# Transformer forward pass: three attention kinds, LRU mixing, dilated attention, feed-forward

A Trainium2 kernel in raw Bass, and a series of changes to it. Each change is traced through the code, then its result is given.

`plan` lays out one list, `STEPS`, of dense weight blocks, drains, attention tiles and recurrence steps, and TensorE, ScalarE and VectorE each walk that list in order. Dense products accumulate in PSUM banks and are split by ScalarE and VectorE into a high and a low part, so that a product of the parts keeps more precision. In the three kinds of `KINDS`, `scores` multiplies `q_dup` and `q_low` by `k_hl`, ScalarE and VectorE turn the scores into weights in `probs`, TensorE transposes these, and `values` multiplies the transposed weights by the value tiles. Nothing is ordered automatically: each PSUM bank has a `bank_full` and a `bank_free` semaphore whose targets `plan` counts in advance, and further semaphores such as `s_qk_high`, `s_p_high` and `s_pv_done` order the SBUF buffers. `ready` gathers the waits that hold TensorE until the queries and keys of an attention are in place.

## The inputs

The reference program's inputs, by name, type and shape:

~~~text
x: float32 [1, 512, 1024]
w_in: float32 [2, 1024, 6152]
forget_bias: float32 [2, 8]
diff_lambda: float32 [2, 4, 64]
diff_subln: float32 [2, 128]
w_out: float32 [2, 1536, 1024]
pre_norm: float32 [2, 1024]
post_norm: float32 [2, 1024]
positions_2: int32 [1, 512]
pre_mix_norm_2: float32 [1, 1024]
w_in_2: float32 [1, 1024, 8704]
conv_w_2: float32 [1, 4, 1024]
conv_b_2: float32 [1, 1024]
w_rg_2: float32 [1, 16, 64, 64]
b_rg_2: float32 [1, 1024]
w_ig_2: float32 [1, 16, 64, 64]
b_ig_2: float32 [1, 1024]
lru_lambda_2: float32 [1, 1024]
w_lru_proj_2: float32 [1, 1024, 1024]
w_attn_proj_2: float32 [1, 512, 1024]
w_out_2: float32 [1, 1024, 1024]
post_mix_norm_2: float32 [1, 1024]
pre_ffn_norm_2: float32 [1, 1024]
w_ffn_gate_2: float32 [1, 1024, 2816]
w_ffn_up_2: float32 [1, 1024, 2816]
w_ffn_down_2: float32 [1, 2816, 1024]
post_ffn_norm_2: float32 [1, 1024]
~~~

## The kernel

This version passes the check below. Parts that the changes do not touch are left out, as marked.

~~~python
import math
import numpy as np
import concourse.bass as bass
from concourse import mybir
S, D, P = 512, 1024, 128
TT, DC = S // P, D // P
DEPTH, HD = 2, 64
KINDS = ("diff", "sb", "fox")
ROT1, ROT2 = 16, 32
H2, G2 = 4, 3
D_FF = 2816
FC = D_FF // P
NEG = -1e30
EPS = 1e-6
BC = 2
COLS = 512
RING = 4
LAM_INIT = [0.8 - 0.6 * math.exp(-0.3 * l) for l in range(DEPTH)]
HEADS_AT = {"diff": (10, 13, 16, 18), "sb": (11, 13, 16, 18), "fox": (12, 14, 16, 18), "dil": (8, 13, 17, 18)}
ATT_STEPS = 19
NORM_CHUNKS = (range(DC // 2), range(DC // 2, DC))
LRU_EARLY = 7
S0, S1, BT, BO = 4, 5, 6, 7
MASKS = ("causal", "strict", "chunk", "prev", "mod4d", "mod4", "mod16d", "mod16")
def plan():
    groups, steps, blocks = [], [], []
    def dense(tag, rows, orient, **more):
        g = dict(tag=tag, n=rows // BC, orient=orient, index=len(groups), first=len(blocks), **more)
        groups.append(g)
        out = []
        for k in range(g["n"]):
            out.append(("block", len(blocks), len(groups) - 1, k, (0, 1, 2, 3)))
            blocks.append((len(groups) - 1, k))
        out.append(("drain", len(groups) - 1))
        return out
    def weave(segments, others):
        out, at = [], 0
        for dense_steps, upto in segments:
            rest = [half for st in dense_steps
                    for half in ([st[:4] + ((0, 1),), st[:4] + ((2, 3),)] if st[0] == "block" else [st])]
            n, seen = sum(st[0] == "block" for st in rest), 0
            for i, other in enumerate(others[at:upto]):
                while rest and (seen < math.ceil(n * (i + 1) / (upto - at)) or rest[0][0] != "block"):
                    seen += rest[0][0] == "block"
                    out.append(rest.pop(0))
                out.append(other)
            out += rest
            at = upto
        return out
    def tile_by_tile(dense_steps):
        *rest, one, two, drain = dense_steps
        return rest + [blk[:4] + ((j,),) for j in range(4) for blk in (one, two)] + [drain]
    def attention(l, kind):
        return [("att", l, kind, n, part) for n in range(ATT_STEPS) for part in range(2)]
    def project(tag, l, ki, m=0):
        turn = KINDS[ki] == "diff" and tag == "qk"
        out = dense(tag, DC, "tok" if turn or tag == "v" else "feat", l=l, kind=KINDS[ki], ki=ki, m=m)
        return out + ([("rope", len(groups) - 1)] if turn else [])
    def output(l, ki):
        return [st for m in range(2) for st in dense("o", 4, "tok", l=l, kind=KINDS[ki], ki=ki, m=m)]
    for l in range(DEPTH):
# ... lines 62 to 67 left out
        for ki, kind in enumerate(KINDS):
            more = ki + 1 < len(KINDS)
            done = 2 * HEADS_AT[kind][0]
            if ki == 0:
                parts = [(project("g", l, 0) + project("v", l, 1), done)]
            else:
                parts = [(output(l, ki - 1) + project("qk", l, ki, 1), 15), (project("g", l, ki), done)]
            parts.append((project("qk", l, ki + 1, 0) if more else [], 2 * ATT_STEPS))
            steps += weave(parts, attention(l, kind))
            if ki == 1:
                steps += project("v", l, 2)
        steps.append(("xback", l))
        steps += tile_by_tile(output(l, len(KINDS) - 1))
        steps.append(("post", l))
    steps.append(("norm", 2))
    steps.append(("spill", 2))
    for m in range(2):
        steps += dense("xr", DC, "feat", m=m)
    between = []
    for tag in ("gr", "gate"):
        for m in range(2):
            between += dense(tag, DC, "feat", m=m, which=0)
    lru = [("lru", part, c) for part in ("decide", "decay", "scale", "scan") for c in range(DC)]
    parts = [[], []]
    for st in between:
        n = sum(x[0] == "block" for x in parts[0])
        parts[bool(parts[1]) or (n == LRU_EARLY and st[0] == "block")].append(st)
    steps += weave([(parts[0], DC), (parts[1], len(lru))], lru)
    for m in range(2):
        steps += dense("mix", DC, "feat", m=m, which=0)
    steps.append(("angles",))
    for g in range(G2):
        for tag in ("q2", "k2"):
            steps += dense(tag, DC, "tok", g=g)
            steps += [("rope", len(groups) - 1)]
        steps += dense("v2", DC, "tok", g=g)
# ... lines 104 to 130 left out
    def take(key, bank, signal=True):
        use[key] = (bank, used[bank], full[bank] + 1 if signal else None)
        used[bank] += 1
        full[bank] += 1 if signal else 0
    marks, count = {}, {}
    def mark(name, key):
        count[name] = count.get(name, 0) + 1
        marks[name, key] = count[name]
    for st in steps:
# ... lines 140 to 160 left out
        elif st[0] == "att":
# ... lines 162 to 185 left out
                    maps += 1
                take(("O", l, kind, value), BO, signal=False)
                if kind == "diff":
                    mark("rms", (l, kind, value))
            if n in HEADS_AT[kind] and part == 1:
                p = HEADS_AT[kind].index(n)
                take(("Y", l, kind, p), BT)
                mark("y_high", (l, kind, p))
                mark("y_low", (l, kind, p))
    return steps, groups, blocks, use, marks
def unit_maps(kind):
    return range(3 if kind == "dil" else 2)
def value_maps(kind):
    return {"diff": range(1), "dil": range(3)}.get(kind, range(2))
STEPS, GROUPS, BLOCKS, USE, MARKS = plan()
NB = len(BLOCKS)
def build(nc, x, wstream, w_ff, f_bias, lam_vec, subln, gains, post_gains, masks, ident_in, sel_in, rope1, positions,
          inv_freq, conv_w, conv_b, w_gates, b_gates, lru_lambda, x_spill, out):
    f32, f32r, bf16, i32 = mybir.dt.float32, mybir.dt.float32r, mybir.dt.bfloat16, mybir.dt.int32
    ALU, ACT, AX = mybir.AluOpType, mybir.ActivationFunctionType, mybir.AxisListType
    cursor = [(nc.sbuf_base + 63) // 64 * 64]
    def at(name, shape, dt, offset=None):
        size = int(np.prod(shape[1:])) * mybir.dt.size(dt)
        if offset is None:
            offset = cursor[0]
            cursor[0] += (size + 63) // 64 * 64
        return nc.alloc_sbuf_tensor_at(name, list(shape), dt, offset=offset)
# ... lines 213 to 248 left out
    PAD = 4
# ... lines 250 to 286 left out
    bank = [nc.alloc_psum_tensor(f"bank{i}", [P, S], f32) for i in range(8)]
    s_high_done = nc.alloc_semaphore("high_done")
    s_low_done = nc.alloc_semaphore("low_done")
    s_block_used = nc.alloc_semaphore("block_used")
    s_consts = nc.alloc_semaphore("consts")
    s_first = nc.alloc_semaphore("first")
    s_dve_step = nc.alloc_semaphore("dve_step")
    s_act_step = nc.alloc_semaphore("act_step")
    s_rows_max = nc.alloc_semaphore("rows_max")
    s_sticks = nc.alloc_semaphore("sticks")
    s_qk_high = nc.alloc_semaphore("qk_high")
    s_v_high = nc.alloc_semaphore("v_high")
    s_p_high = nc.alloc_semaphore("p_high")
    s_soft = nc.alloc_semaphore("soft")
    s_pv_done = nc.alloc_semaphore("pv_done")
    s_rms = nc.alloc_semaphore("rms")
    s_y_high = nc.alloc_semaphore("y_high")
    s_y_low = nc.alloc_semaphore("y_low")
    x_in = [nc.alloc_semaphore(f"x_in{t}") for t in range(TT)]
    s_x_new = nc.alloc_semaphore("x_new")
    s_h_scale = nc.alloc_semaphore("h_scale")
    s_h_rows = nc.alloc_semaphore("h_rows")
    s_norm_high = nc.alloc_semaphore("norm_high")
    s_gain_in = nc.alloc_semaphore("gain_in")
    s_roped = nc.alloc_semaphore("roped")
    s_ff_split = nc.alloc_semaphore("ff_split")
    s_ff_log = nc.alloc_semaphore("ff_log")
    s_ck_ready = nc.alloc_semaphore("ck_ready")
    s_lam_dots = nc.alloc_semaphore("lam_dots")
    s_lam_exp = nc.alloc_semaphore("lam_exp")
    s_spilled = nc.alloc_semaphore("spilled")
    s_wg_in = nc.alloc_semaphore("wg_in")
    s_conv_done = nc.alloc_semaphore("conv_done")
    s_ix_done = nc.alloc_semaphore("ix_done")
    s_exp_done = nc.alloc_semaphore("exp_done")
    s_am_done = nc.alloc_semaphore("am_done")
    s_mult_done = nc.alloc_semaphore("mult_done")
    s_lru_val = nc.alloc_semaphore("lru_val")
    s_lru_high = nc.alloc_semaphore("lru_high")
    s_lru_low = nc.alloc_semaphore("lru_low")
    s_lam_log = nc.alloc_semaphore("lam_log")
    s_lam8_ready = nc.alloc_semaphore("lam8_ready")
    s_ang_ready = nc.alloc_semaphore("ang_ready")
    s_sin_done = nc.alloc_semaphore("sin_done")
    s_mix_high = nc.alloc_semaphore("mix_high")
    s_mix_low = nc.alloc_semaphore("mix_low")
    s_hid_val = nc.alloc_semaphore("hid_val")
    s_hid_high = nc.alloc_semaphore("hid_high")
    s_hid_low = nc.alloc_semaphore("hid_low")
    s_x_back = nc.alloc_semaphore("x_back")
    s_stored = nc.alloc_semaphore("stored")
    s_y_scale = nc.alloc_semaphore("y_scale")
    s_setup = nc.alloc_semaphore("setup")
    loaded = [nc.alloc_semaphore(f"loaded{i}") for i in range(RING)]
    bank_full = [nc.alloc_semaphore(f"bank_full{i}") for i in range(8)]
    bank_free = [nc.alloc_semaphore(f"bank_free{i}") for i in range(8)]
    def full(key):
        return bank_full[USE[key][0]], USE[key][2]
    def drained(key):
        return bank_free[USE[key][0]], USE[key][1] + 1
    def earlier(key):
        return bank_free[USE[key][0]], USE[key][1]
    def tile_full(g, j):
        if j < 3:
            return full(("dense", g, j))
        return s_block_used, GROUPS[g]["first"] + GROUPS[g]["n"]
    def bank_of(key):
        return bank[USE[key][0]]
    def freed(key):
        return bank_free[USE[key][0]]
    def filled(key):
        return bank_full[USE[key][0]]
    def group(tag, **m):
        return next(g for g in GROUPS if g["tag"] == tag and all(g.get(k) == v for k, v in m.items()))
    def group_drained(g):
        return [drained(("dense", g["index"], j)) for j in range(4)]
    def group_turned(g):
        return [drained(("rope", g["index"], j)) for j in range(4)]
    def geometry(kind, a, i):
        first = max(i - 1, 0) if kind == "dil" and a == 0 else 0
        return first, i + 1 - first
    def mask_of(kind, a, i, kb):
        if kind == "dil":
            if a == 0:
                return "causal" if kb == i else "prev"
            return ("mod4", "mod16")[a - 1] + ("d" if kb == i else "")
        return {"diff": "chunk", "sb": "strict", "fox": "causal"}[kind] if kb == i else None
    def p_slot(kind, n, a):
        return (n % 2) * (3 if kind == "dil" else 2) + a
    def operand(g):
        if g["tag"] == "o" or (g["tag"] == "mix" and g["which"] == 1):
            return y_hl
        if g["tag"] == "mix":
            return lru_hl
        return hid_hl if g["tag"] == "down" else act_hl
    LAST = [group("o", l=l, ki=len(KINDS) - 1, m=1)["index"] for l in range(DEPTH)]
    LAST += [group("o2", m=1)["index"], group("down", m=1)["index"]]
    AFTER_NORM = {("qk", 0, 0, 0): 0, ("qk", 1, 0, 0): 1, ("xr", 0, 0, 0): 2, ("ffn", 0, 0, 0): 3}
# ... lines 385 to 391 left out
    def prev_kind(l, kind):
        order = [(i, k) for i in range(DEPTH) for k in KINDS]
        return order[order.index((l, kind)) - 1]
    def norm_blocks(i):
        n = 0
        for st in STEPS:
            if st[:2] == ("norm", i):
                return n
            n += st[0] == "block" and st[4][-1] == 3
    def o_end(l, kind):
        order = [(i, k) for i in range(DEPTH) for k in KINDS] + [(2, "dil")]
        pl, pk = order[order.index((l, kind)) - 1]
        g = group("o", l=pl, kind=pk, m=1)
        return g["first"] + g["n"]
    def ready(pe, l, kind, m=0):
# ... lines 407 to 409 left out
                    pe.wait_ge(*done_tile)
                for done_tile in group_turned(group("k2", g=g)):
                    pe.wait_ge(*done_tile)
            return
        for done_tile in (group_turned if kind == "diff" else group_drained)(group("qk", l=l, kind=kind, m=m)):
            pe.wait_ge(*done_tile)
        if kind == "fox":
            pe.wait_ge(s_ck_ready, l + 1)
    def values_ready(pe, l, kind):
        for v in ([group("v2", g=g) for g in range(G2)] if kind == "dil" else [group("v", l=l, kind=kind)]):
            for done_tile in group_drained(v):
                pe.wait_ge(*done_tile)
    FIRST = [(ident, ident_in), (g_pre, gains)]
    CONSTS = [(mask_b, masks), (sel, sel_in), (wff, w_ff),
              (fb, f_bias), (lv, lam_vec), (sub_g, subln), (rope_1, rope1), (posi, positions),
              (invf, inv_freq), (cw, conv_w), (cb, conv_b), (bg, b_gates), (lam8[:, 0], lru_lambda)]
    def whole(t):
        return t if isinstance(t, bass.AP) else t[tuple(slice(None) for _ in t.shape)]
    with nc.Block() as block:
# ... lines 429 to 466 left out
        def _(pe):
# ... lines 468 to 476 left out
            def product(b, gi, k, tiles):
                g = GROUPS[gi]
                A, w = operand(g), w_hl[:, b % RING]
                if tiles[0] == 0:
# ... lines 481 to 483 left out
                    if g["tag"] == "mix":
                        if g["which"] == 0:
                            pe.wait_ge(s_lru_low, last)
                        else:
                            pe.wait_ge(*drained(("Y", 2, "dil", last - 1)))
                    if g["tag"] == "o2":
                        pe.wait_ge(s_mix_low, last)
                    if g["tag"] == "down":
                        pe.wait_ge(s_hid_low, last)
                if tiles[0] == 0 and (g["tag"], g.get("l", 0), g.get("ki", 0), g.get("m", 0)) in AFTER_NORM:
                    for c in range(k * BC, (k + 1) * BC):
                        pe.wait_ge(*drained(("norm", AFTER_NORM[g["tag"], g.get("l", 0), g.get("ki", 0), g.get("m", 0)], c)))
                if tiles[0] == 0:
                    pe.wait_ge(s_low_done, b + 1)
# ... lines 498 to 506 left out
                                   (A[:, c, 0, as_], A[:, c, 1, as_]), feat,
                                   start=(c == 0), stop=(c == g["n"] * BC - 1))
                    if k == g["n"] - 1 and j < 3:
                        mm.then_inc(filled(("dense", gi, j)), 1)
                if tiles[-1] == 3:
                    mm.then_inc(s_block_used, 1)
            def norm_turn(i, part):
                for c in NORM_CHUNKS[part]:
                    if earlier(("norm", i, c))[1] > 0:
                        pe.wait_ge(*earlier(("norm", i, c)))
                for t in range(TT):
                    if part == 0:
                        pe.wait_ge(s_h_rows, i * TT + t + 1)
                    for c in NORM_CHUNKS[part]:
                        tr = pe.matmul(bank_of(("norm", i, c))[:, t * P:(t + 1) * P], x_res[:, t, c * P:(c + 1) * P],
                                       diag[:, t, :], start=True, stop=True)
                        if t == TT - 1:
                            tr.then_inc(filled(("norm", i, c)), 1)
# ... lines 525 to 533 left out
            def rope_turn(gi, nth):
                pe.wait_ge(s_roped, nth)
                if nth == 1:
                    pe.wait_ge(s_first, 16 * len(FIRST))
                for j in range(4):
                    if earlier(("rope", gi, j))[1] > 0:
                        pe.wait_ge(*earlier(("rope", gi, j)))
                    to = bank_of(("rope", gi, j))
                    for t in range(TT):
                        tr = pe.transpose(to[:, t * P:(t + 1) * P], tok_tmp[:, t, j * P:(j + 1) * P], ident[:, :])
                    tr.then_inc(filled(("rope", gi, j)), 1)
            def scores(l, kind, n):
                p, i = n // 4, n % 4
                for a in unit_maps(kind):
                    first, nb = geometry(kind, a, i)
                    if earlier(("S", l, kind, n, a))[1] > 0:
                        pe.wait_ge(*earlier(("S", l, kind, n, a)))
                    to = bank_of(("S", l, kind, n, a))
                    rows, keys = slice(i * P, (i + 1) * P), slice(first * P, (first + nb) * P)
                    if kind == "dil":
                        pe.matmul(to[:, 0:nb * P], q2[:, a * H2 + p, rows], k2[:, a * H2 + p, keys], start=True, stop=False)
                    else:
                        pe.matmul(to[:, 0:nb * P], q_dup[:, p, a, rows], k_hl[:, p, a, keys], start=True, stop=False)
                        pe.matmul(to[:, 0:nb * P], q_low[:, p, a, rows], k_hl[:, p, a, keys], start=False, stop=False)
                    if kind == "fox":
                        pe.matmul(to[:, 0:nb * P], sel_r[:, 2 * p + a:2 * p + a + 1].broadcast_to([P, P]), ck[:, 0:nb * P],
                                  start=False, stop=False)
                    masked = [kb for kb in range(first, first + nb) if mask_of(kind, a, i, kb)]
                    for kb in masked:
                        cols = slice((kb - first) * P, (kb - first + 1) * P)
                        mm = pe.matmul(to[:, cols], mask_b[:, len(MASKS), :],
                                       mask_b[:, MASKS.index(mask_of(kind, a, i, kb)), :],
                                       start=False, stop=(kb == masked[-1]))
                    mm.then_inc(filled(("S", l, kind, n, a)), 1)
            def turn(l, kind, n, a):
                _, nb = geometry(kind, a, n % 4)
                if earlier(("T", l, kind, n, a))[1] > 0:
                    pe.wait_ge(*earlier(("T", l, kind, n, a)))
                to = bank_of(("T", l, kind, n, a))
                pe.wait_ge(*drained(("S", l, kind, n, 1 if kind == "diff" else a)))
                for kb in range(nb):
                    tr = pe.transpose(to[:, kb * P:(kb + 1) * P],
                                      probs[:, p_slot(kind, n, a), kb * P:(kb + 1) * P], ident[:, :])
                tr.then_inc(filled(("T", l, kind, n, a)), 1)
            def values(l, kind, n):
                p, i = n // 4, n % 4
                if earlier(("O", l, kind, n))[1] > 0:
                    pe.wait_ge(*earlier(("O", l, kind, n)))
                to = bank_of(("O", l, kind, n))
                for a in value_maps(kind):
                    first, nb = geometry(kind, a, i)
                    pe.wait_ge(*drained(("T", l, kind, n, a)))
                    slot = USE["map", l, kind, n, a] % 3
                    for kb in range(nb):
                        keys = slice(kb * P, (kb + 1) * P)
                        if kind in ("sb", "fox"):
                            v, o = vhl[:, kb, 2 * p + a], to[:, a * P:(a + 1) * P]
                            pe.matmul(o, pt_hl[:, slot, 0, keys], v.rearrange("p h d -> p (h d)"),
                                      start=(kb == 0), stop=False)
                            mm = pe.matmul(o[:, HD:P], pt_hl[:, slot, 1, keys], v[:, 1, :],
                                           start=False, stop=(kb == nb - 1))
                            continue
                        v, at_ = (v2, (a * H2 + p) * P) if kind == "dil" else (vv, p * P)
                        mm = pe.matmul(to[:, 0:P], probs_t[:, slot, keys], v[:, first + kb, at_:at_ + P],
                                       start=(a == 0 and kb == 0),
                                       stop=(a == value_maps(kind)[-1] and kb == nb - 1))
                    mm.then_inc(s_pv_done, 1)
            def heads_turn(l, kind, p):
                if earlier(("Y", l, kind, p))[1] > 0:
                    pe.wait_ge(*earlier(("Y", l, kind, p)))
                to = bank_of(("Y", l, kind, p))
                pe.wait_ge(*drained(("O", l, kind, 4 * p + 3)))
                for i in range(TT):
                    tr = pe.transpose(to[:, i * P:(i + 1) * P], y_tok[:, p, i, :], ident[:, :])
# ... lines 608 to 655 left out
        def _(act):
            step = [0]
            def link(ins):
                step[0] += 1
                ins.then_inc(s_act_step, 1)
                act.wait_ge(s_act_step, step[0])
# ... lines 662 to 675 left out
            def norm_row(i, t):
                if i == 0:
                    act.wait_ge(x_in[t], 16)
                else:
                    act.wait_ge(s_x_new, (i - 1) * TT + t + 1)
                row_scale(x_res, t, 0).then_inc(s_h_scale, 1)
# ... lines 682 to 691 left out
            def norm_high(i, part):
                for c in NORM_CHUNKS[part]:
                    act.wait_ge(*full(("norm", i, c)))
                    nc.scalar.activation(act_hl[:, c, 0, :], bank_of(("norm", i, c))[:, :], ACT.Copy,
                                         scale=g_pre[:, i, c:c + 1]).then_inc(s_norm_high, 1)
# ... lines 697 to 703 left out
            def drain(gi):
# ... lines 705 to 718 left out
                for j in range(4):
# ... lines 720 to 737 left out
                    elif tag == "gr":
                        nc.scalar.activation(gelu[:, 4 * g["m"] + j, :], ps[:, :], ACT.Gelu_apprx_tanh).then_inc(done, 1)
                    elif tag == "gate" and g["which"] == 0:
                        if j == 0:
                            act.wait_ge(s_spilled, 32)
                        nc.scalar.activation(mix[:, 4 * g["m"] + j, :], ps[:, :], ACT.Sigmoid).then_inc(done, 1)
                    elif tag == "gate":
                        if j == 0:
                            act.wait_ge(s_pv_done, values_before(gi))
                        nc.scalar.activation(sig[:, 4 * g["m"] + j, :], ps[:, :], ACT.Sigmoid).then_inc(done, 1)
                    elif tag == "ffn" and j < 2:
                        n = 2 * g["m"] + j
                        if n - 1 > 0:
                            act.wait_ge(s_hid_val, n - 1)
                        nc.scalar.activation(probs[:, j, :], ps[:, :], ACT.Silu).then_inc(done, 1)
                    elif tag == "ffn":
                        n = 2 * g["m"] + j - 2
                        act.wait_ge(s_hid_val, n + 1)
                        nc.scalar.activation(hid_hl[:, n, 0, :], probs[:, j, :], ACT.Copy).then_inc(s_hid_high, 1)
                if tag == "g":
                    act.preload_act_table_set("sigmoid_and_others" if g["kind"] == "sb" else "natural_log_exp_and_others")
            def qk_high(g, j, ps):
                p, heads_ = 2 * g["m"] + j // 2, (slice(0, HD), slice(HD, P))
                if j % 2 == 0:
                    if (g["l"], g["ki"]) != (0, 0):
                        act.wait_ge(*full(("S",) + prev_kind(g["l"], g["kind"]) + (4 * p + 3, 1)))
                    for a in range(2):
                        for rows in heads_:
                            ins = nc.scalar.activation(q_dup[rows, p, a, :], ps[heads_[a], :], ACT.Copy, scale=HD ** -0.5)
                else:
                    for a in range(2):
                        ins = nc.scalar.activation(k_hl[heads_[a], p, a, :], ps[heads_[a], :], ACT.Copy)
                ins.then_inc(s_qk_high, 1)
            def rope(gi):
                g = GROUPS[gi]
                for j in range(4):
                    act.wait_ge(*full(("rope", gi, j)))
                    ps = bank_of(("rope", gi, j))
                    if g["tag"] == "qk":
                        qk_high(g, j, ps)
                        continue
                    scale = {"q2": (2 * HD) ** -0.5}.get(g["tag"], 1.0)
                    dst = {"q2": q2, "k2": k2}[g["tag"]]
                    nc.scalar.activation(dst[:, g["g"] * H2 + j, :], ps[:, :], ACT.Copy, scale=scale)\
                        .then_inc(freed(("rope", gi, j)), 1)
            def soften(l, kind, n):
                par = n % 2
                if n >= 2:
                    act.wait_ge(*full(("T", l, kind, n - 2, value_maps(kind)[-1])))
                for a in unit_maps(kind):
                    _, nb = geometry(kind, a, n % 4)
                    row = probs[:, p_slot(kind, n, a), 0:nb * P]
                    ps = bank_of(("S", l, kind, n, a))[:, 0:nb * P]
                    if kind == "sb":
                        act.wait_ge(*full(("S", l, kind, n, a)))
                        nc.scalar.activation(row, ps, ACT.Sigmoid)
                        nc.scalar.activation(ps, ps, ACT.Sigmoid, scale=-1.0).then_inc(s_sticks, 1)
                        continue
                    if kind != "dil" or a == 0:
                        act.wait_ge(s_rows_max, MARKS["rows_max", (l, kind, n, a)])
                    b = 0 if kind == "dil" else a
                    in_bank = kind == "diff" and a == 1
                    nc.scalar.activation(ps if in_bank else row, ps, ACT.Exp, bias=nmax[:, par, b:b + 1],
                                         accum_out=sums[:, par, a:a + 1])\
                        .then_inc(s_soft if in_bank else freed(("S", l, kind, n, a)), 1)
            def turned(l, kind, n, a):
                _, nb = geometry(kind, a, n % 4)
                m = USE["map", l, kind, n, a]
                act.wait_ge(*full(("T", l, kind, n, a)))
                if m > 2:
                    act.wait_ge(s_pv_done, m - 2)
                ps = bank_of(("T", l, kind, n, a))[:, 0:nb * P]
                if kind in ("sb", "fox"):
                    nc.scalar.activation(pt_hl[:, m % 3, 0, 0:nb * P], ps, ACT.Copy).then_inc(s_p_high, 1)
                    return
                nc.scalar.activation(probs_t[:, m % 3, 0:nb * P], ps, ACT.Copy).then_inc(freed(("T", l, kind, n, a)), 1)
            def row_rms(l, n):
                act.wait_ge(s_pv_done, USE["map", l, "diff", n, 0] + 1)
                link(nc.scalar.activation(y_sq[:, :], bank[BO][:, 0:P], ACT.Square, accum_out=stat[:, 16:17]))
                link(nc.scalar.activation(stat[:, 17:18], stat[:, 16:17], ACT.Ln, bias=eps[:, 0:1], scale=1.0 / P))
                nc.scalar.activation(stat[:, 18 + n % 2:19 + n % 2], stat[:, 17:18], ACT.Exp, scale=-0.5)\
                    .then_inc(s_rms, 1)
            def heads(l, kind, p):
# ... lines 821 to 824 left out
                else:
                    act.wait_ge(*drained(("Y", l, kind, p)))
                    src = y_tmp[:, :]
                if p == 0 and (l, kind) != (0, KINDS[0]):
                    act.wait_ge(s_block_used, o_end(l, kind))
                nc.scalar.activation(y_hl[:, p, 0, :], src, ACT.Copy).then_inc(s_y_high, 1)
            def lru(part, c):
                if part == "decide":
                    if c == 0:
# ... lines 834 to 938 left out
        def _(dve):
            step = [0]
            def link(ins):
                step[0] += 1
                ins.then_inc(s_dve_step, 1)
                dve.wait_ge(s_dve_step, step[0])
# ... lines 945 to 958 left out
            def norm_row(i, t):
                dve.wait_ge(s_h_scale, i * TT + t + 1)
                nc.vector.tensor_scalar(diag[:, t, :], ident[:, :], stat[:, 8 + t:9 + t], None, ALU.mult)\
                    .then_inc(s_h_rows, 1)
            def norm(i):
                if i == 0:
                    dve.wait_ge(s_first, 16 * len(FIRST))
                    for t in range(TT):
                        norm_row(0, t)
# ... lines 968 to 1052 left out
            def qk_low(g, j, key):
# ... lines 1054 to 1056 left out
                for a, rows in enumerate(heads_):
# ... lines 1058 to 1061 left out
                    else:
                        ins = nc.vector.tensor_tensor(k_hl[heads_[1 - a], p, a, :], ps[rows, :],
                                                      k_hl[rows, p, a, :].bitcast(f32), ALU.subtract)
                ins.then_inc(freed(key), 1)
            def rope_low(gi):
                if GROUPS[gi]["tag"] == "qk":
                    for j in range(4):
                        qk_low(GROUPS[gi], j, ("rope", gi, j))
            def rope(gi, nth):
                g = GROUPS[gi]
                for t in range(TT):
                    dve.wait_ge(*drained(("dense", gi, t)))
                if g["tag"] in ("q2", "k2"):
                    dve.wait_ge(s_sin_done, 1)
                F, table = (2 * HD, rope_2) if g["tag"] in ("q2", "k2") else (HD, rope_1)
                nh, half = COLS // F, table.shape[3]
                rows = tok_tmp.rearrange("p t (h f) -> p t h f", f=F)
                r1, r2 = rows[:, :, :, 0:half], rows[:, :, :, half:2 * half]
                c = table[:, 0].unsqueeze(2).broadcast_to([P, TT, nh, half])
                s = table[:, 1].unsqueeze(2).broadcast_to([P, TT, nh, half])
                tmp = y_tok[:, 0:2, :, :].rearrange("p a t f -> p (a t f)").rearrange(
                    "p (k t h f) -> p k t h f", k=4, t=TT, h=nh)
                link(nc.vector.tensor_tensor(tmp[:, 0], r1, c, ALU.mult))
                link(nc.vector.tensor_tensor(tmp[:, 1], r2, s, ALU.mult))
                link(nc.vector.tensor_tensor(tmp[:, 2], r2, c, ALU.mult))
                link(nc.vector.tensor_tensor(tmp[:, 3], r1, s, ALU.mult))
                link(nc.vector.tensor_tensor(r1, tmp[:, 0], tmp[:, 1], ALU.subtract))
                nc.vector.tensor_tensor(r2, tmp[:, 2], tmp[:, 3], ALU.add).then_inc(s_roped, 1)
                dve.wait_ge(s_roped, nth)
            def stick(l, kind, n, a):
                _, nb = geometry(kind, a, n % 4)
                row = probs[:, p_slot(kind, n, a), 0:nb * P - 1]
                ps = bank_of(("S", l, kind, n, a))
                back = ps[:, 0:nb * P][:, ::-1]
                dve.wait_ge(s_sticks, MARKS["sticks", (l, kind, n, a)])
                link(nc.vector.tensor_tensor_scan(back, back, zero[:, 0:1].broadcast_to([P, nb * P]), 1.0, ALU.mult, ALU.add))
                nc.vector.tensor_tensor(row, ps[:, 1:nb * P], row, ALU.mult).then_inc(freed(("S", l, kind, n, a)), 1)
            def maxima(l, kind, n):
                par = n % 2
                for a in unit_maps(kind):
                    _, nb = geometry(kind, a, n % 4)
                    dve.wait_ge(*full(("S", l, kind, n, a)))
                    ps = bank_of(("S", l, kind, n, a))
                    if kind == "dil":
                        link(nc.vector.tensor_reduce(stat[:, 32 + a:33 + a], ps[:, 0:nb * P], AX.X, ALU.max))
                    else:
                        nc.vector.tensor_reduce(nmax[:, par, a:a + 1], ps[:, 0:nb * P], AX.X, ALU.max, negate=True)\
                            .then_inc(s_rows_max, 1)
                if kind == "dil":
                    nc.vector.tensor_reduce(nmax[:, par, 0:1], stat[:, 32:35], AX.X, ALU.max, negate=True)\
                        .then_inc(s_rows_max, 1)
            def inverses(l, kind, n):
                par = n % 2
                if kind == "diff":
                    dve.wait_ge(*drained(("S", l, kind, n, 0)))
                    dve.wait_ge(s_soft, MARKS["soft", (l, kind, n, 1)])
                else:
                    for a in unit_maps(kind):
                        dve.wait_ge(*drained(("S", l, kind, n, a)))
                if kind == "dil":
                    link(nc.vector.tensor_reduce(stat[:, 36:37], sums[:, par, 0:3], AX.X, ALU.add))
                    link(nc.vector.reciprocal(rinv[:, n % 4, 0:1], stat[:, 36:37]))
                    return
                link(nc.vector.reciprocal(rinv[:, n % 4, 0:2], sums[:, par, 0:2]))
                if kind == "diff":
                    _, nb = geometry(kind, 0, n % 4)
                    r0, r1 = probs[:, p_slot(kind, n, 0), 0:nb * P], bank_of(("S", l, kind, n, 1))[:, 0:nb * P]
                    link(nc.vector.tensor_tensor(rinv[:, n % 4, 1:2], rinv[:, n % 4, 1:2], lam[:, 4:5], ALU.mult))
                    link(nc.vector.tensor_scalar(r0, r0, rinv[:, n % 4, 0:1], None, ALU.mult))
                    nc.vector.scalar_tensor_tensor(out=r0, in0=r1, scalar=rinv[:, n % 4, 1:2], in1=r0,
                                                   op0=ALU.mult, op1=ALU.add).then_inc(freed(("S", l, kind, n, 1)), 1)
            def turned(l, kind, n, a):
                _, nb = geometry(kind, a, n % 4)
                m = USE["map", l, kind, n, a]
                ps = bank_of(("T", l, kind, n, a))[:, 0:nb * P]
                done = freed(("T", l, kind, n, a))
                if kind in ("sb", "fox"):
                    dve.wait_ge(s_p_high, MARKS["p_high", (l, kind, n, a)])
                    nc.vector.tensor_tensor(pt_hl[:, m % 3, 1, 0:nb * P], ps, pt_hl[:, m % 3, 0, 0:nb * P].bitcast(f32),
                                            ALU.subtract).then_inc(done, 1)
                    return
                dve.wait_ge(*full(("T", l, kind, n, a)))
                if m > 2:
                    dve.wait_ge(s_pv_done, m - 2)
                nc.vector.tensor_copy(probs_t[:, m % 3, 0:nb * P], ps).then_inc(done, 1)
            def outputs(l, kind, n):
                p, i = n // 4, n % 4
                dve.wait_ge(s_pv_done, USE["map", l, kind, n, value_maps(kind)[-1]] + 1)
                dst = y_tok[:, p, i, :]
                o = bank[BO]
                done = freed(("O", l, kind, n))
                if kind == "diff":
                    dve.wait_ge(s_rms, MARKS["rms", (l, kind, n)])
                    nc.vector.tensor_scalar(dst, o[:, 0:P], stat[:, 18 + n % 2:19 + n % 2], None, ALU.mult).then_inc(done, 1)
                    return
                if kind == "dil":
                    nc.vector.tensor_scalar(dst, o[:, 0:P], rinv[:, n % 4, 0:1], None, ALU.mult).then_inc(done, 1)
                    return
                passes = o[:, 0:2 * P].rearrange("p (a h d) -> p a d h", a=2, h=2)
                heads_ = dst.rearrange("p (a d) -> p a d", a=2)
                if kind == "sb":
                    nc.vector.tensor_reduce(heads_, passes, AX.X, ALU.add).then_inc(done, 1)
                    return
                both = o[:, 2 * P:3 * P].rearrange("p (a d) -> p a d", a=2)
                link(nc.vector.tensor_reduce(both, passes, AX.X, ALU.add))
                nc.vector.tensor_tensor(heads_, both, rinv[:, n % 4, 0:2].unsqueeze(2).broadcast_to([P, 2, HD]), ALU.mult)\
                    .then_inc(done, 1)
            def heads(l, kind, p):
                dve.wait_ge(*full(("Y", l, kind, p)))
                ps = bank_of(("Y", l, kind, p))
                if kind == "dil":
                    dve.wait_ge(s_y_high, MARKS["y_high", (l, kind, p)])
                    nc.vector.tensor_tensor(y_hl[:, p, 1, :], ps[:, :], y_hl[:, p, 0, :].bitcast(f32), ALU.subtract)\
                        .then_inc(freed(("Y", l, kind, p)), 1)
# ... lines 1176 to 1184 left out
                nc.vector.tensor_tensor(y_hl[:, p, 1, :], y_tmp[:, :], y_hl[:, p, 0, :].bitcast(f32), ALU.subtract)\
                    .then_inc(s_y_low, 1)
                dve.wait_ge(s_y_low, MARKS["y_low", (l, kind, p)])
            def convolve(c):
                if c % 4 == 0:
                    for done_tile in group_drained(group("xr", m=c // 4)):
                        dve.wait_ge(*done_tile)
                dst = xc[:, c, :]
                link(nc.vector.tensor_scalar(dst, xpad[:, c, 1:1 + S], cw[:, c, 0:1], cb[:, c:c + 1], ALU.mult, ALU.add))
                for j in range(1, 3):
                    link(nc.vector.scalar_tensor_tensor(out=dst, in0=xpad[:, c, 1 + j:1 + j + S], scalar=cw[:, c, j:j + 1],
                                                        in1=dst, op0=ALU.mult, op1=ALU.add))
                nc.vector.scalar_tensor_tensor(out=dst, in0=xpad[:, c, 4:4 + S], scalar=cw[:, c, 3:4], in1=dst,
                                               op0=ALU.mult, op1=ALU.add).then_inc(s_conv_done, 1)
            def lru_low(c):
                dve.wait_ge(s_lru_high, c + 1)
                nc.vector.tensor_tensor(lru_hl[:, c, 1, :], gelu[:, c, :], lru_hl[:, c, 0, :].bitcast(f32), ALU.subtract)\
                    .then_inc(s_lru_low, 1)
            def lru(part, c):
                if part == "decide":
                    if c == 0:
                        dve.wait_ge(s_lam_log, 1)
                        link(nc.vector.tensor_scalar(lam8[:, 2], lam8[:, 0], -1.0, 0.0, ALU.mult, ALU.max))
                        link(nc.vector.tensor_tensor(lam8[:, 2], lam8[:, 2], lam8[:, 1], ALU.add))
                        nc.vector.tensor_scalar(lam8[:, 2], lam8[:, 2], -8.0, None, ALU.mult).then_inc(s_lam8_ready, 1)
                        link(nc.vector.memset(xpad[:, :, 0:PAD], 0.0))
                        convolve(0)
                    if c + 1 < DC:
                        convolve(c + 1)
                    dve.wait_ge(*drained(("i", c)))
                    nc.vector.tensor_tensor(xc[:, c, :], probs[:, 4 + c % 2, :], xc[:, c, :], ALU.mult).then_inc(s_ix_done, 1)
                elif part == "decay":
                    dve.wait_ge(s_exp_done, c + 1)
                    link(nc.vector.tensor_tensor(probs_t[:, 0, :], lru_am[:, c, 0, :], lru_am[:, c, 0, :], ALU.mult))
# ... lines 1219 to 1237 left out
            def angles():
# ... lines 1239 to 1255 left out
                PI = 3.1415925
# ... lines 1257 to 1276 left out
            for st in STEPS:
# ... lines 1278 to 1295 left out
                elif st[0] == "att":
                    _, l, kind, n, part = st
                    if part == 0:
                        if n < 16 and kind != "sb":
                            maxima(l, kind, n)
                        if kind in ("sb", "fox") and 0 <= n - 1 < 16:
                            turned(l, kind, n - 1, 0)
                        if 0 <= n - 2 < 16:
                            outputs(l, kind, n - 2)
                        if n < 16 and kind == "sb":
                            for a in range(2):
                                stick(l, kind, n, a)
                        if n < 16 and kind == "diff":
                            inverses(l, kind, n)
                    else:
                        if 0 <= n - 1 < 16 and kind != "diff":
                            turned(l, kind, n - 1, 1)
                        if n < 16 and kind in ("fox", "dil"):
                            inverses(l, kind, n)
                        if n in HEADS_AT[kind]:
# ... lines 1316 to 1327 left out
def kernel(**inputs):
# ... lines 1329 to 1333 left out
    def by_chunk(v):
        v = v.reshape(v.shape[:-1] + (-1, P))
        return np.ascontiguousarray(np.moveaxis(v, -1, 0))
# ... lines 1337 to 1411 left out
    for name, v in given.items():
        given[name] = v = np.ascontiguousarray(v)
        args[name] = nc.dram_tensor(name, v.shape, mybir.dt.from_np(v.dtype), kind="ExternalInput").ap()
    args["x_spill"] = nc.dram_tensor("x_spill", (P, TT, D), mybir.dt.float32, kind="Internal").ap()
    args["out"] = nc.dram_tensor("out", (1, S, D), mybir.dt.float32, kind="ExternalOutput").ap()
# ... lines 1417 to 1419 left out
~~~

## The check

Each version is built for the chip and then run in the instruction-level simulator with its race detector on. The run must end, and the outputs must be finite and agree with the reference within bounds. A version can fail by a data race (a PSUM bank conflict among them), a semaphore race, a deadlock, NaN or inf, wrong values, a read of memory that it has not written, or a refusal by the build. The simulator fills memory that was never written with NaN and refuses most reads of bytes that still belong to an earlier tile.

## Change 1, to the kernel above

This one passes the check and is taken as given; a later change starts from it.

~~~diff
--- before.py
+++ after.py
@@ -295,6 +295,7 @@
     s_rows_max = nc.alloc_semaphore("rows_max")
     s_sticks = nc.alloc_semaphore("sticks")
     s_qk_high = nc.alloc_semaphore("qk_high")
+    s_q_dup = [nc.alloc_semaphore(f"q_dup_done{m}") for m in range(2)]
     s_v_high = nc.alloc_semaphore("v_high")
     s_p_high = nc.alloc_semaphore("p_high")
     s_soft = nc.alloc_semaphore("soft")
@@ -413,6 +414,7 @@
             return
         for done_tile in (group_turned if kind == "diff" else group_drained)(group("qk", l=l, kind=kind, m=m)):
             pe.wait_ge(*done_tile)
+        pe.wait_ge(s_q_dup[m], 64 * (len(KINDS) * l + KINDS.index(kind) + 1))
         if kind == "fox":
             pe.wait_ge(s_ck_ready, l + 1)
     def values_ready(pe, l, kind):
@@ -768,6 +770,10 @@
                     for a in range(2):
                         ins = nc.scalar.activation(k_hl[heads_[a], p, a, :], ps[heads_[a], :], ACT.Copy)
                 ins.then_inc(s_qk_high, 1)
+                if j % 2 == 0:
+                    act.wait_ge(s_qk_high, MARKS["qk_high", (g["index"], j)])
+                    for a in range(2):
+                        act.dma_start(q_dup[heads_[1 - a], p, a, :].bitcast(f32), q_dup[heads_[a], p, a, :].bitcast(f32)).then_inc(s_q_dup[g["m"]], 16)
             def rope(gi):
                 g = GROUPS[gi]
                 for j in range(4):
~~~

## Change 2, on top of change 1

~~~diff
--- before.py
+++ after.py
@@ -764,8 +764,7 @@
                     if (g["l"], g["ki"]) != (0, 0):
                         act.wait_ge(*full(("S",) + prev_kind(g["l"], g["kind"]) + (4 * p + 3, 1)))
                     for a in range(2):
-                        for rows in heads_:
-                            ins = nc.scalar.activation(q_dup[rows, p, a, :], ps[heads_[a], :], ACT.Copy, scale=HD ** -0.5)
+                        ins = nc.scalar.activation(q_dup[heads_[a], p, a, :], ps[heads_[a], :], ACT.Copy, scale=HD ** -0.5)
                 else:
                     for a in range(2):
                         ins = nc.scalar.activation(k_hl[heads_[a], p, a, :], ps[heads_[a], :], ACT.Copy)
~~~

The change drops ScalarE's write of half `heads_[1 - a]` of `q_dup`, leaving the DMA from half `heads_[a]` as that half's only writer. Two things are to be checked: whether `qk_low` reads only the half of `q_dup` that `qk_high` still writes, and whether the `s_q_dup[m]` wait in `ready` precedes every `scores` read of the copied half.

`qk_high` now runs one activation per `a`, onto `q_dup[heads_[a], p, a, :]` from `ps[heads_[a], :]`. `qk_low` loops `for a, rows in enumerate(heads_)`, which binds `rows` to `heads_[a]`; its printed branch subtracts `k_hl[rows, p, a, :]` on the same rows of `ps`. The rows holding query `a` in `ps` are thus the half that ScalarE still writes. The DMA only reads that half, so it and `qk_low` may overlap.

The copy is issued after `act.wait_ge(s_qk_high, MARKS["qk_high", (g["index"], j)])`, so its source is complete, and it carries the bytes that the dropped activation would have produced. `scores` reads `q_dup[:, p, a, rows]` on all 128 partitions and has no wait for projections of its own; `ready` holds those waits, and `s_q_dup[m]` is among them. A group adds 2 * 2 * 16 = 64, matching the step of the target. The next group of the same `m` copies only after `full` of score tile `4 * p + 3`, so its DMAs cannot complete the count. Both halves are in place for every product.

Verdict: it passes the check.

Result: the version passed the check.

## Change 3, on top of change 2

~~~diff
--- before.py
+++ after.py
@@ -414,7 +414,6 @@
             return
         for done_tile in (group_turned if kind == "diff" else group_drained)(group("qk", l=l, kind=kind, m=m)):
             pe.wait_ge(*done_tile)
-        pe.wait_ge(s_q_dup[m], 64 * (len(KINDS) * l + KINDS.index(kind) + 1))
         if kind == "fox":
             pe.wait_ge(s_ck_ready, l + 1)
     def values_ready(pe, l, kind):
~~~

The change removes from `ready` TensorE's wait on `s_q_dup[m]`, while the DMAs that fill half `heads_[1 - a]` of `q_dup` still increment it. Two things are to be checked: whether the remaining waits order those DMAs before `scores` reads `q_dup`, and whether the next `qk_high` writes of `q_dup` are ordered after the earlier DMAs have finished.

`scores` reads `q_dup[:, p, a, rows]` on all 128 partitions, and 64 of them, `heads_[1 - a]`, are written only by the DMA. What remains in `ready` for `diff` is `group_turned`, four `drained` counts that VectorE raises with `ins.then_inc(freed(key), 1)` in `qk_low`. Both `qk_low` and the DMA follow `qk_high`, yet neither follows the other. `s_q_dup` now appears only in its allocation and in the DMA's `then_inc`, so no engine waits on it for a copy to land.

The Trainium skill ("DMA: Bandwidth & Descriptors") makes the full completion count the sign that the data has landed. Take layer 0, `diff`: ScalarE issues the copies, VectorE frees the rope banks, TensorE passes `ready`, and the first matmul of `scores` reads rows that the copy may still be writing.

The next `qk_high` waits on `full` of score tile `4 * p + 3`. That shows finished matmuls, while a DMA may still be reading the half `heads_[a]` about to be overwritten. This second fault lies behind the scores it waits for, so the read in `scores` is met first.

Verdict: it fails with a data race.

Result: the version failed with a data race.

~~~text
RaceCondition: Single-core race (core 0)
READ(q_dup_63) without proper synchronization with prior op WRITE(q_dup_63) that updates q_dup_done0 to 16, but this READ only waited on q_dup_done0 >= 0. The prior op is SDMA packets on HWDGE queue of Activation (qActDynamicHW) engines 0,1,2,3,4,5,6,7,8,9,10,11,12,13,14,15 (#1 on engine 0).
Prior Instruction I-11403 : ACT DMACopy wait:S[qk_high]>=1 out=[dt.float32@q_dup_63_set+262144:[[4096, 64], [1, 512]]] in=[dt.float32@q_dup_63_set:[[4096, 64], [1, 512]]] queue=qActDynamicHW mode=Copy oob_is_err=True cce_op=AluOpType.bypass single_packet=False ant_dge_precooked=False  update:S[q_dup_done0]+=16
[cut]
~~~

## Change 4, to the kernel above

This one passes the check and is taken as given; later changes start from it.

~~~diff
--- before.py
+++ after.py
@@ -1209,7 +1209,9 @@
                         nc.vector.tensor_scalar(lam8[:, 2], lam8[:, 2], -8.0, None, ALU.mult).then_inc(s_lam8_ready, 1)
                         link(nc.vector.memset(xpad[:, :, 0:PAD], 0.0))
                         convolve(0)
-                    if c + 1 < DC:
+                    if c == DC // 2:
+                        convolve(c)
+                    if c + 1 < DC and c + 1 != DC // 2:
                         convolve(c + 1)
                     dve.wait_ge(*drained(("i", c)))
                     nc.vector.tensor_tensor(xc[:, c, :], probs[:, 4 + c % 2, :], xc[:, c, :], ALU.mult).then_inc(s_ix_done, 1)
@@ -1300,13 +1302,13 @@
                             maxima(l, kind, n)
                         if kind in ("sb", "fox") and 0 <= n - 1 < 16:
                             turned(l, kind, n - 1, 0)
+                        if n < 16 and kind == "diff":
+                            inverses(l, kind, n)
                         if 0 <= n - 2 < 16:
                             outputs(l, kind, n - 2)
                         if n < 16 and kind == "sb":
                             for a in range(2):
                                 stick(l, kind, n, a)
-                        if n < 16 and kind == "diff":
-                            inverses(l, kind, n)
                     else:
                         if 0 <= n - 1 < 16 and kind != "diff":
                             turned(l, kind, n - 1, 1)
~~~

## Change 5, on top of change 4

~~~diff
--- before.py
+++ after.py
@@ -19,7 +19,6 @@
 HEADS_AT = {"diff": (10, 13, 16, 18), "sb": (11, 13, 16, 18), "fox": (12, 14, 16, 18), "dil": (8, 13, 17, 18)}
 ATT_STEPS = 19
 NORM_CHUNKS = (range(DC // 2), range(DC // 2, DC))
-LRU_EARLY = 7
 S0, S1, BT, BO = 4, 5, 6, 7
 MASKS = ("causal", "strict", "chunk", "prev", "mod4d", "mod4", "mod16d", "mod16")
 def plan():
@@ -72,29 +71,22 @@
                 parts = [(project("g", l, 0) + project("v", l, 1), done)]
             else:
                 parts = [(output(l, ki - 1) + project("qk", l, ki, 1), 15), (project("g", l, ki), done)]
-            parts.append((project("qk", l, ki + 1, 0) if more else [], 2 * ATT_STEPS))
+            ahead = project("qk", l, ki + 1, 0) if more else []
+            parts.append((ahead + (project("v", l, 2) if ki == 1 else []), 2 * ATT_STEPS))
             steps += weave(parts, attention(l, kind))
-            if ki == 1:
-                steps += project("v", l, 2)
         steps.append(("xback", l))
         steps += tile_by_tile(output(l, len(KINDS) - 1))
         steps.append(("post", l))
     steps.append(("norm", 2))
     steps.append(("spill", 2))
-    for m in range(2):
-        steps += dense("xr", DC, "feat", m=m)
-    between = []
-    for tag in ("gr", "gate"):
-        for m in range(2):
-            between += dense(tag, DC, "feat", m=m, which=0)
+    steps += dense("xr", DC, "feat", m=0)
     lru = [("lru", part, c) for part in ("decide", "decay", "scale", "scan") for c in range(DC)]
-    parts = [[], []]
-    for st in between:
-        n = sum(x[0] == "block" for x in parts[0])
-        parts[bool(parts[1]) or (n == LRU_EARLY and st[0] == "block")].append(st)
-    steps += weave([(parts[0], DC), (parts[1], len(lru))], lru)
-    for m in range(2):
-        steps += dense("mix", DC, "feat", m=m, which=0)
+    parts = [(dense("xr", DC, "feat", m=1), DC // 2), (dense("gr", DC, "feat", m=0, which=0), DC),
+             (dense("gr", DC, "feat", m=1, which=0), 2 * DC), (dense("gate", DC, "feat", m=0, which=0), 3 * DC + 3),
+             (dense("gate", DC, "feat", m=1, which=0), 3 * DC + 6)]
+    first_mix = dense("mix", DC, "feat", m=0, which=0)
+    steps += weave(parts + [(first_mix[:2], len(lru))], lru) + first_mix[2:]
+    steps += dense("mix", DC, "feat", m=1, which=0)
     steps.append(("angles",))
     for g in range(G2):
         for tag in ("q2", "k2"):
@@ -189,7 +181,7 @@
                     mark("rms", (l, kind, value))
             if n in HEADS_AT[kind] and part == 1:
                 p = HEADS_AT[kind].index(n)
-                take(("Y", l, kind, p), BT)
+                take(("Y", l, kind, p), BT if kind == "dil" else BO)
                 mark("y_high", (l, kind, p))
                 mark("y_low", (l, kind, p))
     return steps, groups, blocks, use, marks
@@ -371,6 +363,8 @@
                 return "causal" if kb == i else "prev"
             return ("mod4", "mod16")[a - 1] + ("d" if kb == i else "")
         return {"diff": "chunk", "sb": "strict", "fox": "causal"}[kind] if kb == i else None
+    def row_tile(kind, n):
+        return n % 4 if kind == "dil" else 3 - n % 4
     def p_slot(kind, n, a):
         return (n % 2) * (3 if kind == "dil" else 2) + a
     def operand(g):
@@ -543,7 +537,7 @@
                         tr = pe.transpose(to[:, t * P:(t + 1) * P], tok_tmp[:, t, j * P:(j + 1) * P], ident[:, :])
                     tr.then_inc(filled(("rope", gi, j)), 1)
             def scores(l, kind, n):
-                p, i = n // 4, n % 4
+                p, i = n // 4, row_tile(kind, n)
                 for a in unit_maps(kind):
                     first, nb = geometry(kind, a, i)
                     if earlier(("S", l, kind, n, a))[1] > 0:
@@ -566,7 +560,7 @@
                                        start=False, stop=(kb == masked[-1]))
                     mm.then_inc(filled(("S", l, kind, n, a)), 1)
             def turn(l, kind, n, a):
-                _, nb = geometry(kind, a, n % 4)
+                _, nb = geometry(kind, a, row_tile(kind, n))
                 if earlier(("T", l, kind, n, a))[1] > 0:
                     pe.wait_ge(*earlier(("T", l, kind, n, a)))
                 to = bank_of(("T", l, kind, n, a))
@@ -576,7 +570,7 @@
                                       probs[:, p_slot(kind, n, a), kb * P:(kb + 1) * P], ident[:, :])
                 tr.then_inc(filled(("T", l, kind, n, a)), 1)
             def values(l, kind, n):
-                p, i = n // 4, n % 4
+                p, i = n // 4, row_tile(kind, n)
                 if earlier(("O", l, kind, n))[1] > 0:
                     pe.wait_ge(*earlier(("O", l, kind, n)))
                 to = bank_of(("O", l, kind, n))
@@ -785,7 +779,7 @@
                 if n >= 2:
                     act.wait_ge(*full(("T", l, kind, n - 2, value_maps(kind)[-1])))
                 for a in unit_maps(kind):
-                    _, nb = geometry(kind, a, n % 4)
+                    _, nb = geometry(kind, a, row_tile(kind, n))
                     row = probs[:, p_slot(kind, n, a), 0:nb * P]
                     ps = bank_of(("S", l, kind, n, a))[:, 0:nb * P]
                     if kind == "sb":
@@ -801,7 +795,7 @@
                                          accum_out=sums[:, par, a:a + 1])\
                         .then_inc(s_soft if in_bank else freed(("S", l, kind, n, a)), 1)
             def turned(l, kind, n, a):
-                _, nb = geometry(kind, a, n % 4)
+                _, nb = geometry(kind, a, row_tile(kind, n))
                 m = USE["map", l, kind, n, a]
                 act.wait_ge(*full(("T", l, kind, n, a)))
                 if m > 2:
@@ -1089,7 +1083,7 @@
                 nc.vector.tensor_tensor(r2, tmp[:, 2], tmp[:, 3], ALU.add).then_inc(s_roped, 1)
                 dve.wait_ge(s_roped, nth)
             def stick(l, kind, n, a):
-                _, nb = geometry(kind, a, n % 4)
+                _, nb = geometry(kind, a, row_tile(kind, n))
                 row = probs[:, p_slot(kind, n, a), 0:nb * P - 1]
                 ps = bank_of(("S", l, kind, n, a))
                 back = ps[:, 0:nb * P][:, ::-1]
@@ -1099,7 +1093,7 @@
             def maxima(l, kind, n):
                 par = n % 2
                 for a in unit_maps(kind):
-                    _, nb = geometry(kind, a, n % 4)
+                    _, nb = geometry(kind, a, row_tile(kind, n))
                     dve.wait_ge(*full(("S", l, kind, n, a)))
                     ps = bank_of(("S", l, kind, n, a))
                     if kind == "dil":
@@ -1145,7 +1139,7 @@
                     dve.wait_ge(s_pv_done, m - 2)
                 nc.vector.tensor_copy(probs_t[:, m % 3, 0:nb * P], ps).then_inc(done, 1)
             def outputs(l, kind, n):
-                p, i = n // 4, n % 4
+                p, i = n // 4, row_tile(kind, n)
                 dve.wait_ge(s_pv_done, USE["map", l, kind, n, value_maps(kind)[-1]] + 1)
                 dst = y_tok[:, p, i, :]
                 o = bank[BO]
~~~

The change reweaves the value projection and LRU steps, moves `Y` to `BO` except for `dil`, and reverses row tiles through `row_tile` except for `dil`. Two things are to be checked: whether the early `project("v", l, 2)` overwrites `vhl` only after the `sb` `values` have read it, and whether every `geometry` call, including VectorE's `inverses` and `turned`, uses the tile `scores` used.

For `ki == 1` the last segment of `weave` spans attention entries 22 to 37 and holds 16 half blocks, eight of `qk` and eight of `v`, one per entry. The `v` drain therefore stands just before `n = 18`, part 1. VectorE's `outputs` for tile 15 stands at `n = 17`, part 0, so in the step list the overwrite of `vhl` lies behind the last `sb` values.

`row_tile` gives 3 for `n = 0`. `scores`, `soften`, `turn`, ScalarE's `turned` and `values` now use `geometry(kind, a, 3)`: `nb` is 4. VectorE's `turned` keeps `geometry(kind, a, n % 4)`: `nb` is 1. For the first `sb` tile of layer 0, ScalarE writes `pt_hl[:, m % 3, 0, 0:512]` and VectorE only `pt_hl[:, m % 3, 1, 0:128]`. `diff` uses `probs_t`, so neither has filled the rest before.

`values` loops `kb` over 4, and at `kb = 1` multiplies `pt_hl[:, slot, 1, keys]`, columns 128 to 255, which this tile never received. `inverses` has the same mismatch for `diff`: at `n = 0` it normalises 128 of 512 columns. At that tile the exponentials were written, so there the fault only distorts numbers. At `n = 3` it covers 512 columns of a `probs` slot in which tiles 1 and 3 wrote at most 384, and the printed lines do not show whether the rest was filled earlier. The `pt_hl` read is refused outright.

Verdict: it reads memory that it has not written, or goes out of bounds.

Result: the version read memory that it had not written, or went out of bounds.

~~~text
RuntimeError: Attempt to read data for sbuf tensor pt_hl_56 (id: 13) accessed memory that's potentially conflicting with
  - probs_55 (line 204, 
~~~
